# A change to a kernel

A Trainium2 kernel in raw Bass. Each change is traced through the code before it is run; then its result is given, and at the end why.

## The inputs

From the reference program:

~~~python
D_MODEL = 1024
BATCH = 1
SEQ = 2048
DEPTH = 1
HEAD_DIM = 64
DIFF_HEADS = 4
DIFF_V_DIM = 2 * HEAD_DIM
SWA_Q_HEADS = 8
SWA_KV_HEADS = 2
SWA_GROUP = SWA_Q_HEADS // SWA_KV_HEADS
WINDOW = 128
Q_BLOCK = 128
ROPE_THETA = 10000.0
N_GROUPS = 4
EXPERTS_PER_GROUP = 8
N_EXPERTS = N_GROUPS * EXPERTS_PER_GROUP
TOP_K_IN_GROUP = 2
EXPERT_FF = 512
EXPERT_BLOCK = 256
EPS = 1e-6
NEG = -1e30
DIFF_QK_COLS = DIFF_HEADS * 2 * HEAD_DIM
DIFF_V_COLS = DIFF_HEADS * DIFF_V_DIM
SWA_Q_COLS = SWA_Q_HEADS * HEAD_DIM
SWA_KV_COLS = SWA_KV_HEADS * HEAD_DIM
IN_COLS = 2 * DIFF_QK_COLS + DIFF_V_COLS + SWA_Q_COLS + 2 * SWA_KV_COLS
MIX_WIDTH = DIFF_V_COLS + SWA_Q_COLS
SPLITS = [DIFF_QK_COLS, 2 * DIFF_QK_COLS, 2 * DIFF_QK_COLS + DIFF_V_COLS,
          2 * DIFF_QK_COLS + DIFF_V_COLS + SWA_Q_COLS,
          2 * DIFF_QK_COLS + DIFF_V_COLS + SWA_Q_COLS + SWA_KV_COLS]
kernel_name = "hymba_diffattn_swasink_hiermoe"
_drawn_inputs = setup_inputs
def setup_inputs(seed: int = 0) -> dict:
    key = jax.random.key(seed)
    ks = jax.random.split(key, 20)
    f32 = jnp.float32
    L, D = DEPTH, D_MODEL
    nrm = lambda k, shape, s: jax.random.normal(k, shape, f32) * s
    return {
        "x": nrm(ks[0], (BATCH, SEQ, D), 1.0),
        "norm1_g": 1.0 + nrm(ks[1], (L, D), 0.05),
        "w_in": nrm(ks[2], (L, D, IN_COLS), D ** -0.5),
        "lambda_q1": nrm(ks[3], (L, HEAD_DIM), 0.1),
        "lambda_k1": nrm(ks[4], (L, HEAD_DIM), 0.1),
        "lambda_q2": nrm(ks[5], (L, HEAD_DIM), 0.1),
        "lambda_k2": nrm(ks[6], (L, HEAD_DIM), 0.1),
        "subln_g": 1.0 + nrm(ks[7], (L, DIFF_V_DIM), 0.05),
        "sinks": nrm(ks[8], (L, SWA_Q_HEADS), 0.5),
        "w_out": nrm(ks[9], (L, MIX_WIDTH, D), MIX_WIDTH ** -0.5),
        "norm2_g": 1.0 + nrm(ks[10], (L, D), 0.05),
        "w_router_group": nrm(ks[11], (L, D, N_GROUPS), D ** -0.5),
        "b_router_group": nrm(ks[12], (L, N_GROUPS), 0.01),
        "w_router_expert": nrm(ks[13], (L, D, N_EXPERTS), D ** -0.5),
        "b_router_expert": nrm(ks[14], (L, N_EXPERTS), 0.01),
        "w_gate": nrm(ks[15], (L, N_EXPERTS, D, EXPERT_FF), D ** -0.5),
        "w_up": nrm(ks[16], (L, N_EXPERTS, D, EXPERT_FF), D ** -0.5),
        "w_down": nrm(ks[17], (L, N_EXPERTS, EXPERT_FF, D), EXPERT_FF ** -0.5),
        "final_g": 1.0 + nrm(ks[18], (D,), 0.05),
    }
def setup_inputs(seed=0):
    import zlib
    import numpy as np
    out = dict(_drawn_inputs(seed))
    spreads = {}
    factors = {'lambda_q2': 200.0,
     'sinks': 25.583,
     'b_router_group': 3.837,
     'b_router_expert': 3.902,
     'lambda_q1': 2.896}
    for name, (base, spread) in spreads.items():
        noise = np.random.default_rng([zlib.crc32(name.encode()), seed]).standard_normal(out[name].shape)
        drawn = base * np.exp(spread * noise) if base else spread * noise
        out[name] = __import__('jax').numpy.asarray(drawn.astype(out[name].dtype))
    for name, factor in factors.items():
        out[name] = (out[name] * factor).astype(out[name].dtype)
    return out
~~~

## The kernel

This version passes the check below. Parts that the changes do not touch are left out, as marked.

~~~python
import math
from contextlib import ExitStack
import numpy as np
import concourse.bass as bass
from concourse import mybir
F32 = mybir.dt.float32
F32R = mybir.dt.float32r
BF16 = mybir.dt.bfloat16
I32 = mybir.dt.int32
ALU = mybir.AluOpType
ACT = mybir.ActivationFunctionType
AX = mybir.AxisListType
# ... lines 13 to 16 left out
TILES = SEQ // P
HD = 64
DIFF_HEADS = 4
# ... lines 20 to 46 left out
def projection(nc, sem, x, norm1_g, w_in, rope, ident_d, ident, power, passed, qk_d, v_d):
    with ExitStack() as ctx:
# ... lines 49 to 107 left out
        with nc.Block() as block:
# ... lines 109 to 291 left out
            def _(pe):
# ... lines 293 to 297 left out
                def group(t, s, g):
# ... lines 299 to 301 left out
                    if not (static(t) and t == 0):
                        if g == 0:
                            pe.wait_ge(rope_read, t * 4 - 3)
                        elif g == 1:
# ... lines 306 to 340 left out
def attention(nc, sem, qk_d, v_d, lambdas, sinks, ident, passed, masks_d, o_d, mix_d, acc_d, n2_d, slots_d, empty_d,
# ... lines 342 to 361 left out
    STEPS = []
# ... lines 363 to 370 left out
    N = len(STEPS)
    ROWS = len(ORDER)
# ... lines 373 to 376 left out
    LAST = {m: max(n for n in range(N) if STEPS[n][5] == m) for m in range(ROWS)}
    ENDS = {n: m for m, n in LAST.items()}
    STATS = [7 if ORDER[m][0] == "window" else 6 if LAST[m] > FIRST[m] else 1 for m in range(ROWS)]
    STAT_END = [sum(STATS[:m + 1]) for m in range(ROWS)]
    LONG = [m for m in range(ROWS) if LAST[m] > FIRST[m]]
    PLACE = [sum(ORDER[k][0] == ORDER[m][0] for k in range(m)) for m in range(ROWS)]
# ... lines 383 to 389 left out
    with ExitStack() as ctx:
# ... lines 391 to 460 left out
        with nc.Block() as block:
            @block.sync
            def _(sp):
# ... lines 464 to 497 left out
                for m, (kind, h, i) in enumerate(ORDER):
# ... lines 499 to 507 left out
                    sp.dma_start(o_d[i * P:(i + 1) * P, h * DV:(h + 1) * DV], o[:, PLACE[m] % KEEP, :])\
                        .then_inc(stored[PLACE[m] % KEEP], 16)
# ... lines 510 to 523 left out
            def _(act):
# ... lines 525 to 535 left out
                for n in range(SLOTS):
                    if ENDS.get(n - 1) in LONG:
                        m = ENDS[n - 1]
                        a, b = FIRST[m], LAST[m] + 1
# ... lines 540 to 559 left out
                    if n - LAG - 1 in ENDS:
                        m = ENDS[n - LAG - 1]
                        act.wait_ge(pv_done, LAST[m] + 3)
# ... lines 563 to 567 left out
                        else:
                            if PLACE[m] >= KEEP:
                                act.wait_ge(stored[PLACE[m] % KEEP], 16 * (PLACE[m] // KEEP))
                            act.copy(o[:, PLACE[m] % KEEP, :], o_ps[:, 0:DV]).then_inc(o_ready, 1)
# ... lines 572 to 602 left out
            def _(dve):
# ... lines 604 to 622 left out
                def row_maximum(m):
                    a, b, end = FIRST[m], LAST[m] + 1, STAT_END[m]
# ... lines 625 to 637 left out
                def row_scale(m):
                    a, b, end = FIRST[m], LAST[m] + 1, STAT_END[m]
# ... lines 640 to 684 left out
            def _(pe):
# ... lines 686 to 726 left out
                def times_v(u):
# ... lines 728 to 739 left out
                    else:
                        for b in range(w // P):
                            mm = pe.matmul(o_ps[:, 0:DV], aT[:, u % 2, b * P:(b + 1) * P], v[:, h % 2, j // P + b, :],
                                           start=(u == FIRST[m] and b == 0), stop=(u == LAST[m] and b == w // P - 1))
# ... lines 744 to 759 left out
def output_projection(nc, sem, x, o_d, mix_d, wo_hi, wo_lo, wo_raw, wo_split, subln_g, norm2_g, w_rg, b_rg, w_re, b_re,
# ... lines 761 to 764 left out
    DK = DIFF_HEADS
# ... lines 766 to 769 left out
    LAST = TILES - 1
    with ExitStack() as ctx:
# ... lines 772 to 780 left out
        o_raw = sb("o_raw", [P, 2, DK, DV])
        osq = sb("osq", [P, DK, DV], BF16)
        oss = sb("oss", [P, 2, DK])
        ovar = sb("ovar", [P, 2, DK])
        orstd = sb("orstd", [P, 2, DK])
        onorm = sb("onorm", [P, 2, DK, DV])
        swaT = sb("swaT", [P, 2, KD - DK, P])
# ... lines 788 to 812 left out
        both = sb("both5", [P, 2, E], BF16)
        before = sb("before5", [P, 2, E], BF16)
# ... lines 815 to 833 left out
        small_ps = ps("small_ps", [P, 512])
        oT_ps = ps("oT_ps", [P, DK, P])
        lg_ps = [small_ps[:, 0:LOGITS]] * LAST + [proj[:, 0, 0, 0:LOGITS]]
        rank_ps = [small_ps[:, 64:64 + E]] * LAST + [proj[:, 1, 0, 0:E]]
# ... lines 838 to 862 left out
        n2T_ready = sem("p4_n2T_ready")
        lg_ready = sem("p4_lg_ready")
        lg_taken = sem("p4_lg_taken")
# ... lines 866 to 872 left out
        place_step = sem("p5_place_step")
# ... lines 874 to 877 left out
        PLACE = 12
        PLACED = TILES * PLACE
        with nc.Block() as block:
            @block.vector
            def _(dve):
# ... lines 883 to 894 left out
                def sub_norm(t, s):
# ... lines 896 to 898 left out
                    for hd in range(DK):
# ... lines 900 to 903 left out
                def low_swa(t, s):
                    dve.wait_ge(swa_high, t + 1)
                    dve.tensor_tensor(mixT_lo[:, s, DK:, :], swaT[:, s, :, :], mixT_hi[:, s, DK:, :], ALU.subtract)\
                        .then_inc(swa_split, 1)
                def low_o(t, s):
                    dve.wait_ge(o_high, t + 1)
                    dve.tensor_tensor(mixT_lo[:, s, 0:DK, :], oT_ps[:, :, :], mixT_hi[:, s, 0:DK, :], ALU.subtract)\
# ... lines 911 to 916 left out
                def choose(t, s):
# ... lines 918 to 923 left out
                    dve.tensor_tensor(lg[:, s, PAD:], lg_ps[t][:, G:], br_sb[:, G:], ALU.add).then_inc(lg_taken, 1)
# ... lines 925 to 936 left out
                    dve.wait_ge(lg_taken, t + 1)
# ... lines 938 to 952 left out
                def place(t, s):
                    base = t * PLACE
                    dve.wait_ge(counted, t + 1)
                    if t < LAST:
                        dve.tensor_tensor(before[:, 1 - s, :], before[:, s, :], both[:, s, :], ALU.add)
                    dve.tensor_tensor(prod[:, :, :], hot[:, s, :, :],
                                      rank_ps[t].unsqueeze(1).to_broadcast([P, TOPK, E]), ALU.mult)\
                        .then_inc(place_step, 1)
                    dve.tensor_scalar(home[:, :], eidx_f[:, s, :], float(SLOT_BLOCKS), None, ALU.mult)\
                        .then_inc(place_step, 1)
                    for k, op in ((0, ALU.is_lt), (1, ALU.is_gt)):
                        dve.tensor_tensor(later[:, k:k + 1], eidx_f[:, s, 0:1], eidx_f[:, s, 1:2], op)\
                            .then_inc(place_step, 1)
                    dve.wait_ge(place_step, base + 4)
                    with nc.allow_low_precision(reason="ranks are integers below SEQ"):
                        dve.tensor_reduce(rank[:, :], prod[:, :, :], AX.X, ALU.add).then_inc(place_step, 1)
                    dve.wait_ge(place_step, base + 5)
                    dve.tensor_scalar(rank_block[:, :], rank[:, :], 7, None, ALU.arith_shift_right).then_inc(place_step, 1)
                    dve.scalar_tensor_tensor(out=place_to[:, :], in0=rank[:, :], scalar=float(LISTED), in1=home[:, :],
                                             op0=ALU.mult, op1=ALU.add).then_inc(place_step, 1)
                    dve.scalar_tensor_tensor(out=pair[:, t, :, 2].bitcast(I32), in0=later[:, :], scalar=float(SEQ),
                                             in1=consts[:, 2, t:t + 1].to_broadcast([P, TOPK]),
                                             op0=ALU.mult, op1=ALU.add).then_inc(place_step, 1)
                    dve.wait_ge(place_step, base + 8)
                    dve.scalar_tensor_tensor(out=dest[:, t, :], in0=rank_block[:, :], scalar=1.0 - P * LISTED,
                                             in1=place_to[:, :], op0=ALU.mult, op1=ALU.add).then_inc(place_step, 1)
                    dve.wait_ge(gate_exp, 2 * t + 2)
                    dve.scalar_tensor_tensor(out=den[:, :], in0=vexp[:, s:s + 1], scalar=1.0, in1=gsum[:, s:s + 1],
                                             op0=ALU.add, op1=ALU.mult).then_inc(place_step, 1)
                    dve.wait_ge(place_step, base + 10)
                    dve.reciprocal(pair[:, t, 0, 1:2], den[:, :]).then_inc(place_step, 1)
                    dve.wait_ge(place_step, base + 11)
                    dve.tensor_tensor(pair[:, t, 1, 1:2], pair[:, t, 0, 1:2], vexp[:, s:s + 1], ALU.mult)\
                        .then_inc(place_step, 1)
                def block_table():
                    dve.wait_ge(counted, TILES + 1)
                    dve.tensor_scalar(count_i[0:E, :], count_ps, float(P - 1), None, ALU.add).then_inc(place_step, 1)
                    dve.wait_ge(place_step, PLACED + 1)
                    dve.tensor_scalar(nb_i[0:E, :], count_i[0:E, :], 7, None, ALU.arith_shift_right)\
                        .then_inc(place_step, 1)
                    dve.wait_ge(place_step, PLACED + 2)
                    dve.tensor_scalar(nb[0:E, :], nb_i[0:E, :], 1.0, None, ALU.max).then_inc(place_step, 1)
                    dve.wait_ge(counted, TILES + 2)
                    dve.tensor_copy(start_row[:, :], start_ps).then_inc(place_step, 1)
                    dve.wait_ge(place_step, PLACED + 4)
                    dve.tensor_copy(starts[0:1, :], start_row[:, :]).then_inc(place_step, 1)
                    dve.tensor_scalar(end_row[:, :], start_row[:, 1:], -1.0, None, ALU.add).then_inc(place_step, 1)
                    dve.wait_ge(place_step, PLACED + 6)
# ... lines 1001 to 1009 left out
                for t in range(TILES):
                    s = t % 2
                    residual(t, s)
                    if t < LAST:
# ... lines 1014 to 1034 left out
                place(LAST - 1, 1 - LAST % 2)
                choose(LAST, LAST % 2)
                place(LAST, LAST % 2)
                block_table()
            @block.scalar
            def _(act):
                def square_o(t, s):
                    act.wait_ge(tile_in[s], 32 * (t // 2 + 1))
                    if t >= 1:
                        act.wait_ge(oss_ready, DK * t)
                    if t >= 2:
                        act.wait_ge(onorm_ready, t - 1)
                    for hd in range(DK):
                        act.activation(osq[:, hd, :], o_raw[:, s, hd, :], ACT.Square, scale=1.0 / math.sqrt(DV),
                                       accum_out=oss[:, s, hd:hd + 1]).then_inc(oss_ready, 1)
                def high_swa(t, s):
# ... lines 1051 to 1054 left out
                    act.copy(mixT_hi[:, s, DK:, :], swaT[:, s, :, :]).then_inc(swa_high, 1)
                def high_o(t, s):
                    act.wait_ge(o_turned, t + 1)
                    act.copy(mixT_hi[:, s, 0:DK, :], oT_ps[:, :, :]).then_inc(o_high, 1)
# ... lines 1059 to 1061 left out
                    act.copy(piece((wg[0], wu[0]), k), raw).then_inc(hi_ready, 1)
                def turned_n2(t, s):
                    act.wait_ge(n2_turned, t + 1)
                    act.copy(n2T[:, s, :, :], n2t_ps[:, :, :]).then_inc(n2T_ready, 1)
                def gate_exps(t, s):
                    act.wait_ge(choose_step, t * CHOOSE + 8)
                    if t >= 2:
                        act.wait_ge(place_step, (t - 1) * PLACE)
                    if t >= 1:
                        act.wait_ge(gate_exp, 2 * t)
                    act.activation(gexp[:, :], lg[:, s, 0:G], ACT.Exp, bias=ngmax[:, s:s + 1],
                                   accum_out=gsum[:, s:s + 1]).then_inc(gate_exp, 1)
                    act.activation(vexp[:, s:s + 1], top[:, s, 0:1], ACT.Exp, bias=top[:, s, 1:2], scale=-1.0)\
                        .then_inc(gate_exp, 1)
                high_swa(0, 0)
                square_o(0, 0)
                square_o(1, 1)
                high_swa(1, 1)
                high_o(0, 0)
                for t in range(TILES):
                    s = t % 2
                    if t >= 1:
                        turned_n2(t - 1, 1 - s)
                    if t < LAST:
                        high_o(t + 1, 1 - s)
                    act.wait_ge(h_ready, t + 1)
                    if t >= 2:
                        act.wait_ge(n2_ready, t - 1)
                    if t >= 1:
                        act.wait_ge(ss_ready, t)
                    act.activation(sq[:, :], h[:, s, :], ACT.Square, scale=1.0 / math.sqrt(D),
                                   accum_out=ss[:, s:s + 1]).then_inc(ss_ready, 1)
                    if t + 2 < TILES:
                        square_o(t + 2, s)
                        high_swa(t + 2, s)
                    if t < EARLY:
                        high_w(t)
                    if t >= 2:
                        gate_exps(t - 2, s)
                turned_n2(LAST, LAST % 2)
                gate_exps(LAST - 1, 1 - LAST % 2)
                gate_exps(LAST, LAST % 2)
            @block.gpsimd
            def _(pool):
                def sub_root(t, s):
                    pool.wait_ge(oss_ready, t * DK + DK)
                    pool.tensor_tensor(ovar[:, s, :], oss[:, s, :], power[:, 1:2].to_broadcast([P, DK]), ALU.add)\
                        .then_inc(ovar_ready, 1)
                    pool.wait_ge(ovar_ready, t + 1)
                    pool.tensor_tensor(orstd[:, s, :], ovar[:, s, :], power[:, 0:1].to_broadcast([P, DK]), ALU.pow)\
                        .then_inc(orstd_ready, 1)
                def scatter(t):
                    pool.wait_ge(place_step, (t + 1) * PLACE)
                    pool.wait_ge(placed, 1)
                    for k in range(TOPK):
                        pool.indirect_dma_start(slots_d, bass.IndirectOffsetOnAxis(ap=dest[:, t, k:k + 1], axis=0),
                                                pair[:, t, k, :], None).then_inc(scattered, 16)
                sub_root(0, 0)
                sub_root(1, 1)
                pool.wait_ge(tables_ready, 1)
                for k in range(TOPK):
                    ins = pool.tensor_copy(pair[:, :, k, 0].bitcast(I32), tok_i[:, :])
                ins.then_inc(placed, 1)
                for t in range(TILES):
                    s = t % 2
                    pool.wait_ge(ss_ready, t + 1)
                    pool.tensor_tensor(var[:, s:s + 1], ss[:, s:s + 1], power[:, 1:2], ALU.add).then_inc(var_ready, 1)
                    pool.wait_ge(var_ready, t + 1)
                    pool.tensor_tensor(rstd[:, s:s + 1], var[:, s:s + 1], power[:, 0:1], ALU.pow)\
                        .then_inc(rstd_ready, 1)
                    if t + 2 < TILES:
                        sub_root(t + 2, s)
                    if t >= 3:
                        scatter(t - 3)
                for t in range(LAST - 2, TILES):
                    scatter(t)
                pool.wait_ge(scattered, 16 * TOPK * TILES)
                pool.sem_inc(placed, 1)
            @block.tensor
            def _(pe):
# ... lines 1142 to 1148 stand in the diff
                        if t >= 2:
                            pe.wait_ge(h_ready, t - 1)
                    for k in ks:
                        for half in range(2):
# ... lines 1153 to 1159 stand in the diff
                    if t >= 1:
                        pe.wait_ge(o_split, t)
                    for hd in range(DK):
                        mm = pe.transpose(oT_ps[:, hd, :], onorm[:, s, hd, :], ident[:, :])
                    mm.then_inc(o_turned, 1)
                def turn(t, s):
                    pe.wait_ge(n2_ready, t + 1)
                    if t >= 1:
                        pe.wait_ge(n2T_ready, t)
                    for k in range(KD):
                        mm = pe.transpose(n2t_ps[:, k, :], n2[:, s, k * P:(k + 1) * P], ident[:, :])
# ... lines 1171 to 1181 stand in the diff
                    pe.matmul(rank_ps[t], ones[:, :], before[:, s, :], start=False, stop=True).then_inc(counted, 1)
                spin(pe, oT_ps[:, 0, :], ident[:, :], 20)
                for t in range(TILES):
                    s = t % 2
                    project(t, s, range(DK, KD))
                    if t == 0:
                        turn_o(0, 0)
                    if t == 1:
                        pe.wait_ge(const_in, CONSTS)
                    if t == 2:
# ... lines 1192 to 1201 stand in the diff
                spin(pe, spare, ident[:, :], 20)
                turn(LAST, LAST % 2)
                spin(pe, spare, ident[:, :], 8)
                count(LAST - 1, 1 - LAST % 2)
                route(LAST, LAST % 2)
                count(LAST, LAST % 2)
                for last, a in ((False, before), (True, both)):
                    mm = pe.matmul(count_ps, a[:, LAST % 2, :], ones[:, 0:1], start=not last, stop=last)
                mm.then_inc(counted, 1)
                pe.wait_ge(place_step, PLACED + 3)
                pe.matmul(start_ps, nb[0:E, :], tri[0:E, 0:E + 1], start=True, stop=True).then_inc(counted, 1)
            raw = next_raw()
            @block.sync
            def _(sp):
                def load(t, s):
                    sp.dma_start(swaT[:, s, :, :], mix_d[:, :, t * P:(t + 1) * P].rearrange("b p t -> p b t"))\
                        .then_inc(tile_in[s], 16)
                    sp.dma_start(o_raw[:, s, :, :].rearrange("p h d -> p (h d)"), o_d[t * P:(t + 1) * P, :])\
                        .then_inc(tile_in[s], 16)
                def load_x(t, s):
                    sp.dma_start(h[:, s, :], x[t * P:(t + 1) * P, :]).then_inc(x_in[s], 16)
                sp.dma_start(go_bc[:, :], row_broadcast(subln_g, DV)).then_inc(early_in, 16)
                load(0, 0)
                load_x(0, 0)
                load(1, 1)
                load_x(1, 1)
                sp.dma_start(g_bc[:, :], row_broadcast(norm2_g, D)).then_inc(const_in, 16)
                sp.dma_start(wr_sb[:, :, 0:N_GROUPS], w_rg.rearrange("(k p) n -> p k n", p=P)).then_inc(const_in, 16)
                sp.dma_start(wr_sb[:, :, N_GROUPS:], w_re.rearrange("(k p) n -> p k n", p=P)).then_inc(const_in, 16)
                sp.dma_start(br_sb[:, 0:N_GROUPS], row_broadcast(b_rg, N_GROUPS)).then_inc(const_in, 16)
                sp.dma_start(br_sb[:, N_GROUPS:], row_broadcast(b_re, N_EXPERTS)).then_inc(const_in, 16)
                sp.dma_start(tri_f[:, :], tables_d[0, :, :]).then_inc(table_in, 16)
                sp.dma_start(consts[:, :, :], tables_d[1, :, 0:3 * E].rearrange("p (a e) -> p a e", a=3))\
                    .then_inc(table_in, 16)
                def load_w(k):
                    if k >= 2:
                        sp.wait_ge(lo_ready, k - 1)
                    else:
                        sp.wait_ge(wo_split, WO_SPLITS)
                    sp.dma_start(wo_raw[:, k % 2, :].rearrange("p (a b) -> p a b", a=(2, 4, 1)[k // 4]),
                                 source_piece(w_d, 0, k)).then_inc(early_raw[k % 2], 16)
                for t in range(TILES):
                    s = t % 2
                    if t == LAST:
                        sp.wait_ge(proj_ready, TILES)
                        for e, j in FIRST_LOADS:
                            load_pair(sp, w_d, raw, raw_in, e, j)
                    sp.wait_ge(h_ready, t + 1)
                    sp.dma_start(acc_d[t * P:(t + 1) * P, :], h[:, s, :]).then_inc(h_stored[s], 16)
                    if t + 2 < TILES:
                        load(t + 2, s)
                    if t < EARLY:
                        load_w(t)
                    sp.wait_ge(n2_ready, t + 1)
                    sp.dma_start(n2_d[t * P:(t + 1) * P, :], n2[:, s, :]).then_inc(stored[s], 16)
                    if t + 2 < TILES:
                        sp.wait_ge(h_stored[s], 16 * (t // 2 + 1))
                        load_x(t + 2, s)
                for s in range(2):
                    sp.wait_ge(stored[s], 8 * TILES)
                    sp.wait_ge(h_stored[s], 8 * TILES)
MAX_TOK = 1e30
BLOCKS = 64
FF = 512
KF = FF // P
PIECES = 12
PW = 1024
PAIRS = PIECES // 2
EARLY_PIECES = 8
HALF = FF // 2
def piece(w, k):
    if k < 4:
        return w[0][:, 2 * k:2 * k + 2, :]
    if k < 8:
        half, rows = (k - 4) // 2, (k - 4) % 2
        return w[1][:, 4 * rows:4 * rows + 4, half * HALF:(half + 1) * HALF]
    return w[2][:, k - 8:k - 7, :]
def source_piece(w_d, e, k):
    return piece([w[bass.ds(e, 1), :, :].rearrange("o (k p) n -> p (o k) n", p=P) for w in w_d], k)
def source_pair(w_d, e, j):
# ... lines 1282 to 1293 left out
def experts(nc, sem, n2_d, acc_d, slots_d, empty_d, final_g, power, out, w_gate, w_up, w_down, ident, passed, wg, wu, starts, ends, hi_ready,
# ... lines 1295 to 1297 left out
    with ExitStack() as ctx:
# ... lines 1299 to 1369 left out
        def wait_used(eng, b, e, k):
            if k in SIGNALLED:
                eng.wait_ge(piece_used, e * len(SIGNALLED) + (SIGNALLED.index(k) + 1))
            elif k == 3:
                eng.wait_ge(g_done, b + 1)
            elif k == PIECES - 1:
# ... lines 1376 to 1380 left out
        with nc.Block() as block:
# ... lines 1382 to 1480 left out
            def _(act):
# ... lines 1482 to 1494 left out
                def one_block(b, e, replaced, here, after):
                    def highs(*ks):
                        if replaced:
                            for k in ks:
# ... lines 1499 to 1529 left out
            def _(dve):
# ... lines 1531 to 1554 left out
                def one_block(b, e, replaced, here, after):
                    def lows(*ks):
                        if replaced:
                            for k in ks:
# ... lines 1559 to 1726 left out
~~~

## The check

Each version is built for the chip and then run in the instruction-level simulator with its race detector on. The run must end, and the outputs must be finite and agree with the reference within bounds. A version can fail by a data race, a semaphore race, a deadlock, NaN or inf, wrong values, a read of memory that it has not written, or a refusal by the build. The simulator fills memory that was never written with NaN and refuses most reads of bytes that still belong to an earlier tile.

## Change 1, to the kernel above

~~~diff
--- before.py
+++ after.py
@@ -1142,7 +1142,7 @@
                 def project(t, s, ks):
                     if ks[0] == 0:
                         pe.wait_ge(o_split, t + 1)
-                    else:
+                    elif ks[0] == DK:
                         pe.wait_ge(swa_split, t + 1)
                         if t == 0:
                             pe.wait_ge(wo_split, WO_SPLITS)
@@ -1153,7 +1153,7 @@
                             cols = slice(half * 512, (half + 1) * 512)
                             mm = split_product(pe, proj[:, s, half, :], mixT_hi[:, s, k, :], mixT_lo[:, s, k, :],
                                                wo_hi[:, k, cols], wo_lo[:, k, cols], k == DK, k == DK - 1)
-                    if ks[0] == 0:
+                    if ks[-1] == DK - 1:
                         mm.then_inc(proj_ready, 1)
                 def turn_o(t, s):
                     pe.wait_ge(onorm_ready, t + 1)
@@ -1171,11 +1171,15 @@
                     mm.then_inc(n2_turned, 1)
                 def route(t, s):
                     pe.wait_ge(n2T_ready, t + 1)
+                    if 2 <= t < LAST:
+                        pe.wait_ge(place_step, (t - 2) * PLACE + 1)
                     for k in range(KD):
                         mm = pe.matmul(lg_ps[t], n2T[:, s, k, :], wr_sb[:, k, :], start=(k == 0), stop=(k == KD - 1))
                     mm.then_inc(lg_ready, 1)
                 def count(t, s):
                     pe.wait_ge(choose_step, (t + 1) * CHOOSE)
+                    if t < LAST - 2:
+                        pe.wait_ge(lg_taken, t + 2)
                     if t >= 1:
                         pe.wait_ge(place_step, (t - 1) * PLACE + 1)
                     pe.matmul(rank_ps[t], tri[:, :], both[:, s, :], start=True, stop=False)
@@ -1192,10 +1196,13 @@
                         pe.wait_ge(tables_ready, 1)
                     if t >= 1:
                         turn(t - 1, 1 - s)
-                    project(t, s, range(DK))
+                    project(t, s, range(DK // 2))
+                    if t >= 3:
+                        count(t - 3, 1 - s)
+                    project(t, s, range(DK // 2, DK))
                     if t < LAST:
                         turn_o(t + 1, 1 - s)
-                    if t >= 2:
+                    if t == LAST:
                         count(t - 2, s)
                     if t >= 1:
                         route(t - 1, 1 - s)
~~~

### Trace

1. The diff, hunk by hunk.
 - `project`: the wait branch `else` becomes `elif ks[0] == DK`. Touches waits on `swa_split`, `wo_split`, `h_ready`.
 - `project`: the increment of `proj_ready` moves from `ks[0] == 0` to `ks[-1] == DK - 1`.
 - `route`: a new wait on `place_step` for 2 <= t < LAST, before writes to `lg_ps[t]` (bank of `small_ps`).
 - `count`: a new wait `lg_taken >= t + 2` for t < LAST - 2, before writes to `rank_ps[t]` (same bank).
 - PE loop: the o-part of the projection is cut into k 0..1 and 2..3, `count(t - 3, 1 - s)` goes between, and the old `count(t - 2, s)` stays only for t == LAST.

2. Do the three `project` calls keep their waits and their signal? DK is 4 (`DK = DIFF_HEADS`).
 - range(4,8): `ks[0] == DK`, so it waits `swa_split >= t+1`, and for t >= 2 `h_ready >= t-1`. Its last k is 7, so no increment.
 - range(0,2): it waits `o_split >= t+1`. Its last k is 1, so no increment.
 - range(2,4): no wait. Its operands `mixT_hi/lo[:, s, 2:4]` were covered by the `o_split` wait just before on the same queue. Its last k is 3, so it increments once.
 `proj_ready` is thus t+1 after tile t, and the last matmul of the tile carries it.

3. Does the accumulation survive the interruption? `start` is `k == DK`, the first matmul in each half; `stop` is `k == DK - 1`. Between k=1 and k=3 stand only the `count` matmuls. They set `start=True` on `small_ps`, a 2 KiB bank of its own ([P, 512] fp32). The PSUM page of the Trainium skill says the first-matmul flag clears bits only in the bank it writes, so the bits in `proj` remain. The final tile's `rank_ps` in `proj` belongs to `count(LAST)`, after all projections.

4. Slots and coverage of `count`. At t=3 the call is `count(0, 1-1=0)`; at t=8, s=0, it is `count(5, 1)`; at t=15, s=1, `count(12, 0)`, then `count(13, 1)`. The tail gives `count(14, 0)` and `count(15, 1)`. Parities match, every tile is counted once and in order, and `counted` reaches t+1 after `count(t)`. `PLACED`, `TILES + 1` and `TILES + 2` keep their meaning.

5. PE order is now route(u+1), count(u), route(u+2), count(u+1). Can count(u) hit the bank while the vector engine reads logits of u+1? `lg_ps[t][:, G:]` is read by the instruction carrying `.then_inc(lg_taken, 1)`, and `choose` itself waits `lg_taken, t + 1`, so there is one increment per tile. count(0) waits `lg_taken >= 2`, count(5) waits 7, count(12) waits 14: each is choose(u+1). The read of columns 0:G is in a left-out line; if it stands before the signalled one, the FIFO vector queue covers it.

6. Can route overwrite ranks, or collide while they are read? route(2), PE trip 3, follows count(0) and waits `place_step >= 1`: the first increment of place(0) is on the `prod` read of `rank_ps`. route(7) waits 5*12+1 = 61, place(5). route(14) waits 145, place(12). Route 0 and 1 precede every count. No rank is unread at these points.

7. At t=15 the order is count(12), count(13), route(14). count(13) has no `lg_taken` wait, but waits `choose_step >= 14*CHOOSE`, the whole of choose(13), and `place_step >= 145`. route(14) then writes the bank after count(13), while place(13) is still owed. This is the old pattern count(t-2), route(t-1). It is safe when the vector queue has choose(14) before place(13), because choose(14) needs route(14). The calls are in left-out lines; the tail shows only `place(LAST - 1)`, `choose(LAST)`, and there `lg_ps[LAST]` sits in another bank, which fits a loop order of choose(u+1), place(u).

8. Do later counts find intact `both` and `before`? count(u) reads `both[:, u%2]`. Its next writer is choose(u+2), which in that order follows place(u), and place(u) waits `counted >= u+1`. `before[:, u%2]` was written by place(u-1) before its signalled `prod` instruction; count(u) waits `(u-1)*PLACE+1`. Its next writer is place(u+1), after `counted >= u+2`. Both buffers are held long enough.

9. Can the delayed count make a cycle? PE trip t now needs choose(t-2) taken and place(t-4) begun before it signals `proj_ready` t+1 and before `turn_o(t + 1)`. The vector loop starts trip t with `residual(t, s)`, which consumes the projection. So choose(t-2) must lie in vector trip t-1 or earlier. If the loop does choose(t-1) and then place(t-2) in trip t, this holds. In trip 8 that is choose(7), place(6); PE trip 9 needs `lg_taken >= 8` and `place_step >= 61`, both already passed.

10. The other direction: place(t-2) in vector trip t now needs count(t-2) from PE trip t+1. Before it stand range(4,8) of t+1 (`swa_split >= t+2`), `turn(t)` (`n2_ready >= t+1`, `n2T_ready >= t`) and range(0,2) (`o_split >= t+2`). The ACT part of `n2T_ready` and `o_split` is met by `turned_n2(t - 1)` and `high_o(t + 1)` at the head of its trip t. The vector part needs low_swa(t+1), low_o(t+1) and the n2 write of t ahead of place(t-2) on that queue. If place stood between residual(t) and the n2 write, PE would wait on `n2_ready` and the vector engine on `counted` for ever. The deciding lines are left out. This remains the one open danger.

11. ACT and Pool against the delay. `gate_exps(t - 2)` waits `place_step >= (t-3)*12`. That needs count(t-3) in PE trip t, whose ACT inputs come from trip t-1 (`high_o(t)`) and the head of trip t. place(t-3) also needs `gate_exp >= 2(t-3)+2`, from ACT trip t-1. No cycle. Pool's `scatter(t - 3)` waits the same place after `rstd` of t has been issued, so it does not hold back n2(t). Sync waits for no count.

12. Weighing. The `proj_ready` signal, the accumulation, the parities and both directions of sharing `small_ps` close on printed lines or on the order of the queue. The riskiest new access is count(u) writing the bank that route(u+1) filled; `pe.wait_ge(lg_taken, t + 2)` closes it, and the route direction is closed by `(t - 2) * PLACE + 1`. What could still fail is a deadlock if place precedes the n2 write within a vector trip. Pool scattering t-3 in trip t and ACT issuing the gate of t-2 late in trip t are compatible with a place late in the trip. The forecast is a pass, with deadlock as the chief alternative.

Verdict before the run: it passes the check (chance of passing: 74 in 100).

### Result

The version failed with a data race.

~~~text
PsumBankConflict: PSUM bank conflict (core 0): PE WRITE(small_ps) and the earlier DVE READ(small_ps) both use PSUM bank 6, partitions 0-31, and nothing orders them: the earlier instruction is DVE instruction #1232 and engine PE is only synchronized with DVE instructions through #1228.
Prior Instruction I-11612 : DVE TensorTensor out=[dt.float32@lg5_set+8:[[80, 128], [1, 32]]] in=[dt.float32@small_ps_set+4:[[512, 128], [1, 32]], dt.float32@b_router_sb_set+4:[[36, 128], [1, 32]]] op=AluOpType.add  update:S[p4_lg_taken]++1
Current Instruction I-13471 :  PE Matmult wait:S[p4_n2T_ready]>=2 out=[dt.float32@small_ps_set:[[512, 128], [1, 36]]] in=[dt.float32@w_router_sb_set:[[288, 128], [1, 36]], dt.float32@n2T_set+1024:[[2048, 128], [1, 128]]] start_tensor_calc=True stop_tensor_calc=False tile_size=(128, 128) tile_position=(0, 0) 
~~~

## Trying a fix

The PE write is `route(1)`: it waits `p4_n2T_ready` >= 2 and starts columns 0:36 of `small_ps`. The DVE read is the add over `lg_ps[t][:, G:]` that increments `p4_lg_taken`, in `choose(0)`. Formerly trip 2 ran `count(0)`, with its wait for `choose_step` >= CHOOSE, before `route(1)`. The line `if t == LAST:` in place of `if t >= 2:` moves `count(0)` to trip 3, so nothing holds `route(1)` behind that read. Step 6 looked only for unread ranks, not logits. A repair must supply `lg_taken` >= 1 before `route(1)`; restoring the count would undo the change. From `route(2)` to `route(14)` the preceding `count(t - 2)` already waits for `lg_taken` >= t, and `route(LAST)` uses another bank.

~~~diff
--- before.py
+++ after.py
@@ -1172,4 +1172,6 @@
                 def route(t, s):
                     pe.wait_ge(n2T_ready, t + 1)
+                    if t == 1:
+                        pe.wait_ge(lg_taken, 1)
                     if 2 <= t < LAST:
                         pe.wait_ge(place_step, (t - 2) * PLACE + 1)
~~~

`choose(0)` needs only `route(0)` from trip 1, and the original waited for all of it at the same trip, so the new wait should close no cycle. The next `lg_taken` increment, of `choose(1)`, follows `route(1)` through its logits, so the count is safe. The remaining risk is a hidden deadlock: `place` waiting for the delayed `count` ahead of the n2 write on the vector queue, whose lines are left out. A pass is more likely. Chance of passing: 77 in 100.

The patched version passed the check.

The pass confirms that the missing wait was the fault and that no deadlock was hidden behind it; the patched version was not run on a chip. The patch cures the fault, and gives up only the freedom of `route(1)` to start before tile 0's logits are read. That `choose(0)` "needs only `route(0)`" rests on left-out lines of `choose`. So do two other points: that the read of columns 0:G stands before the read that increments `lg_taken`, and that `choose(1)` waits for `route(1)`. The word "must" in the try is too strict: a wait for `choose_step` >= CHOOSE before `route(1)`, as the kernel had before the change, would also order the two.

## Why change 1 failed

The PSUM page of the Trainium skill forbids a TensorE write and a VectorE read in one bank and quadrant at once. A chip can raise the collision and return wrong data, or overwrite unread logits; whether the two meet on a given chip run was not tested. Before the change, the wait on `choose_step` in `count(0)` kept them apart, although it stands in `count` and not in `route`.

The trace in hindsight. Step 6 went wrong. It closed routes 0 and 1 with "Route 0 and 1 precede every count. No rank is unread at these points." Only rank readers were asked about; the logits of the previous tile, in the same columns, were not. Its last sentence is also untrue of `route(14)`: `count(13)` has just written ranks that `place(13)` has yet to read, as step 7 says.

Step 5 checked count(u) against the logits of u+1, but no step checked route(u+1) against those of u. Listing the waits that PE passes in trips 1 and 2 before `route(1)` would have shown the gap, as would asking which wait left with the moved `count(t - 2, s)`. Step 12 then wrongly called both directions of sharing `small_ps` closed, and step 10 had wrongly called the deadlock "the one open danger".

Step 11 is also false: `gate_exps(t - 2)` waits `place_step` (t-3)*12, the end of place(t-4), so it needs count(t-4) from PE trip t-1, not count(t-3). Its conclusion of no cycle is unaffected. Step 3 misplaces the interruption: the `count` matmuls stand between k=1 and k=2, and the k=2 matmuls also lie between k=1 and k=3. Its conclusion holds.

The deadlock suspected in step 10 did not appear in the patched version, whose vector queue is unchanged.

To carry over. When a call is moved later in a queue, list the waits it carried and check every instruction that now runs ahead of it, in each trip that the move alters, the first and last included. Each conflicting pair of accesses that those waits ordered must still be ordered by something else. In a PSUM bank this covers any two engines in one quadrant, whatever the columns and whichever tile the data belongs to.
